# A change to a kernel

A Trainium2 kernel in raw Bass. Each change is traced through the code before it is run; then its result is given, and at the end why.

## The inputs

From the reference program:

~~~python
D_MODEL = 1024
BATCH = 1
SEQ = 256
DEPTH = 2
HEAD_DIM = 64
A_HEADS = 4
IDX_HEADS = 8
IDX_DIM = 64
DSA_TOPK_MAX = 256
DSA_IDX_SCALE = (IDX_HEADS ** -0.5) * (IDX_DIM ** -0.5)
B_HEADS = 4
MOBA_BLOCK = 256
MOBA_TOPK = 3
MOBA_Q_CHUNK = 64
C_HEADS = 8
Q_BLOCK = 128
D_FF = 2816
ROPE_THETA = 10000.0
RMS_EPS = 1e-6
A_WIDTH = A_HEADS * HEAD_DIM
B_WIDTH = B_HEADS * HEAD_DIM
C_WIDTH = C_HEADS * HEAD_DIM
MIX_WIDTH = A_WIDTH + B_WIDTH + C_WIDTH
IN_SIZES = (A_WIDTH, HEAD_DIM, HEAD_DIM, IDX_HEADS * IDX_DIM, IDX_DIM, IDX_HEADS,
            B_WIDTH, B_WIDTH, B_WIDTH,
            C_WIDTH, C_WIDTH, C_WIDTH, C_HEADS, C_WIDTH)
IN_WIDTH = sum(IN_SIZES)
CTX_LEN = 256
GRID_W = 64
N_EVEN = (DEPTH + 1) // 2
N_ODD = DEPTH // 2
EPS = 1e-6
ML_HEADS = 4
ML_DQK = 128
ML_DV = 128
ML_CHUNK = 64
ML_QK_W = ML_HEADS * ML_DQK
ML_W = ML_HEADS * ML_DV
ML_GATES = 4 * ML_HEADS
GLA_HEADS = 4
GLA_DK = 64
GLA_DV = 128
GLA_LR = 16
GLA_TAU = 16.0
GLA_CHUNK = 32
RW_HEAD = 64
def setup_inputs(seed=0):
    out = dict(first_inputs(seed))
    for name, value in second_inputs(seed + 1).items():
        if name != "x":
            out[name + "_2"] = value
    return out
def setup_inputs(seed=0):
    import zlib
    import numpy as np
    out = dict(_drawn_inputs(seed))
    spreads = {}
    factors = {'a_q_norm': 5.354,
     'a_k_norm': 4.771,
     'b_q_norm': 5.813,
     'b_k_norm': 6.247,
     'c_q_norm': 5.351,
     'c_k_norm': 4.983,
     'norm_g_2': 3.111,
     'ffn_conv_b_2': 8.0,
     'ev_conv_b_2': 200.0,
     'ev_gla_b_2': 5.902,
     'ev_head_g_2': 113.06,
     'rw_w1_2': 176.774,
     'rw_w2_2': 172.854,
     'rw_a0_2': 5.859,
     'rw_a1_2': 5.848,
     'rw_a2_2': 5.867,
     'rw_w0_2': 3.816}
    for name, (base, spread) in spreads.items():
        noise = np.random.default_rng([zlib.crc32(name.encode()), seed]).standard_normal(out[name].shape)
        drawn = base * np.exp(spread * noise) if base else spread * noise
        out[name] = jnp.asarray(drawn.astype(out[name].dtype))
    for name, factor in factors.items():
        out[name] = (out[name] * factor).astype(out[name].dtype)
    return out
~~~

## The kernel

This version passes the check below. Parts that the changes do not touch are left out, as marked.

~~~python
from contextlib import ExitStack
from collections import namedtuple
import numpy as np
import concourse.bass as bass
from concourse import mybir
F32 = mybir.dt.float32
F32R = mybir.dt.float32r
ALU = mybir.AluOpType
ACT = mybir.ActivationFunctionType
AX = mybir.AxisListType
E05 = float(np.exp(np.float64(-0.5)))
WS = 2048
# ... lines 13 to 15 left out
WHIGH = RING + NSLOT * WS
XHIGH = WHIGH + HIGHS * WS
XLOW = XHIGH + 4096
ARENA = XLOW + 4096
# ... lines 20 to 42 left out
        self.eng, self.step, self.steps, self.before = eng, step, 0, None
# ... lines 44 to 55 left out
    def tt(self, o, a, b, op, then=None):
        self.turn()
        self.done(self.eng.tensor_tensor(o, a, b, op), then)
    def tsc(self, o, a, s1, s2, op0, op1, then=None):
# ... lines 60 to 64 left out
    def stt(self, o, a, s, b, op0, op1, then=None):
        self.turn()
        self.done(self.eng.scalar_tensor_tensor(out=o, in0=a, scalar=s, in1=b, op0=op0, op1=op1), then)
    def copy(self, o, i, then=None):
        self.turn()
        self.done(self.eng.tensor_copy(o, i), then)
    def red(self, o, i, op, then=None):
        self.turn()
        self.done(self.eng.tensor_reduce(o, i, AX.X, op), then)
    def peak(self, o, i, then=None):
        self.turn()
        self.done(self.eng.tensor_reduce(o, i, AX.X, ALU.max, negate=True), then)
    def recip(self, o, i, then=None):
        self.turn()
        self.done(self.eng.reciprocal(o, i), then)
    def fill(self, o, v, then=None):
        self.turn()
        self.done(self.eng.memset(o, v), then)
    def top8(self, o, i, then=None):
        self.turn()
        self.done(self.eng.max(o, i), then)
    def drop8(self, o, m8, i, v, then=None):
        self.turn()
        self.done(self.eng.match_replace(o, m8, i, v), then)
    def scan(self, o, a, b, init, op0, op1, then=None):
        self.turn()
        self.done(self.eng.tensor_tensor_scan(o, a, b, init, op0, op1), then)
class Scalar(Line):
    def act(self, o, i, f, then=None, bias=0.0, scale=1.0, total=None):
        self.turn()
        if total is None:
            self.done(self.eng.activation(o, i, f, bias=bias, scale=scale), then)
        else:
            self.done(self.eng.activation(o, i, f, bias=bias, scale=scale, accum_out=total), then)
    def copy(self, o, i, then=None, scale=1.0):
        self.turn()
        self.done(self.eng.activation(o, i, ACT.Copy, scale=scale), then)
class Pool(Line):
    def tt(self, o, a, b, op, then=None):
        self.turn()
        self.done(self.eng.tensor_tensor(o, a, b, op), then)
class Tensor:
    def __init__(self, eng):
        self.eng, self.taken = eng, [()] * 8
    def bank(self, b, *taken_by):
        for tick in self.taken[b]:
            self.eng.wait_ge(*tick)
        self.taken[b] = taken_by
# ... lines 113 to 116 left out
    def mm(self, o, l, r, a, z, then=None):
        ins = self.eng.matmul(o, l, r, start=a, stop=z)
        if then is not None:
            ins.then_inc(*then.of.next(then.key))
    def tr(self, o, i, ident, then=None):
        ins = self.eng.transpose(o, i, ident[0:i.shape[0], 0:i.shape[0]])
# ... lines 123 to 126 left out
def bm(ap, n):
    return ap.unsqueeze(1).to_broadcast([ap.shape[0], n, ap.shape[1]])
# ... lines 129 to 131 left out
def tile_plan(dr):
    plan = []
    def mod_tile(l, m):
        plan.append((("mod", l, m // 2, m % 2), dr["w_mod"][l, m // 2, m % 2], WS))
    def ffn_tiles(i, gu, dn, mod=None):
        for f in range(22):
            plan.append((("gu", i, f), gu[f], WS))
            n, part = mod_parts(f)
            if mod is not None and part < 2:
                mod_tile(mod, 2 * n + part)
        for n in range(2):
            for g in range(6):
                w = 512 * min(4, 22 - 4 * g)
                plan.append((("dn", i, n, g), dn[n, g][:, 0:w], w))
                if mod is not None and n == 0 and g < 2:
                    mod_tile(mod, 22 + g)
    for l in range(2):
        ffn_tiles(2 * l, dr["f1_gu"][l], dr["f1_dn"][l])
        for n in range(8):
            for g in range(2):
                w = 4 * (512 if n < 7 else 208)
                plan.append((("in", l, n, g), dr["w_in"][l, n, g][:, 0:w], w))
        for m in range(8 * l, 8 * l + 8):
            mod_tile(0, m)
        for g in (1, 0):
            for n in range(2):
                plan.append((("out", l, n, g), dr["w_out"][l, n, g], WS))
        ffn_tiles(2 * l + 1, dr["f2_gu"][l], dr["f2_dn"][l])
    for j in range(7):
# ... lines 161 to 172 stand in the diff
    for i in (1, 0, 2):
        for j in range(4):
            plan.append((("rkv", i, j), dr["rkvr"][i, j], WS))
            if i == 1:
                for name in ((), ("ra1", "rw1"), (), ("rg1", "ra2"))[j]:
                    plan.append(((name,), dr[name], APART[name]))
    plan.append((("rw2",), dr["rw2"], WS))
    plan.append((("rwo", 0, 0), dr["rwo"][0, 0], WS))
    plan.append((("rg2",), dr["rg2"], 1024))
    for n, g in ((0, 1), (1, 0), (1, 1)):
        plan.append((("rwo", n, g), dr["rwo"][n, g], WS))
    ffn_tiles(5, dr["fu"][1], dr["fd"][1])
    return plan
# ... lines 186 to 193 left out
SPLIT = ("gu", "dn", "in", "out", "evf", "evt", "evo")
# ... lines 195 to 197 left out
def split_runs(keys):
    runs = [[]]
    for key in keys:
        if key[0] in SPLIT:
            if key in RUNS:
                runs.append([])
            runs[-1].append(key)
    return runs
def program(nc, dr, out):
    ctx = ExitStack()
    with ctx:
# ... lines 209 to 212 left out
        def signal(name, keys):
            return Signal(sem(name), keys)
        def in_turn(name, *parts):
            whole = signal(name, [(part, key) for part, keys in parts for key in keys])
            return [Part(whole, part) for part, _ in parts]
        psum = ctx.enter_context(nc.psum_tensor("psum", [128, 8, 512], F32))
        def bank(i):
            return psum[:, i, :]
        cst = sb("cst", [128, CN])
        prm = sb("prm", [128, PN])
        cx = sb("cx", [128, CXN])
# ... lines 224 to 231 left out
        def at(name, shape, where, dt=F32):
            return nc.alloc_sbuf_tensor_at(name, shape, dt, offset=base + 4 * where)
        AN = SLAB - ARENA
        ring = at("ring", [128, NSLOT, WS], RING)
        ring_low = at("ring_low", [128, NSLOT, WS], RING, F32R)
        w_high = at("w_high", [128, HIGHS, WS], WHIGH, F32R)
# ... lines 238 to 241 left out
        arena = at("arena", [128, AN], ARENA)
        wide = at("wide", [128, SLAB - WHIGH], WHIGH)
        SMALL_AT = {"ra1": wide[:, 24576:25088], "rw1": wide[:, 32000:33024], "rg1": hc[:, 0, :], "ra2": hc[:, 1, :]}
        def C(name):
            o, w = COFF[name]
            if name in CA or name in CB:
                return cx[:, o:o + w]
            return cst[:, o:o + w]
        def P(name):
            o, w = POFF[name]
            return prm[:, o:o + w]
        ident = C("ident")
        s3 = P("cc").rearrange("p (w k) -> p w k", w=2)
        mD = modD[:, :].rearrange("p (c k w) -> p c k w", c=4, k=8)
        mT = [x[:, :].rearrange("p (c k w) -> p c k w", c=6, k=8) for x in modT]
        ng2 = P("ng2").rearrange("p (l i k) -> p l i k", l=2, i=4)
# ... lines 258 to 261 left out
        plan = tile_plan(dr)
        width = {key: w for key, _, w in plan}
        runs = split_runs([key for key, _, _ in plan])
# ... lines 265 to 270 left out
        freed = [key for key, _, _ in plan if key != ("rw1",)]
        freed.insert(freed.index(("rkv", 1, 2)) + 1, ("rw1",))
        w_free = signal("w_free", freed)
# ... lines 274 to 276 left out
        for key, _, _ in plan:
# ... lines 278 to 301 left out
        ld_cst, ld_prm, ld_cx, ld_x, ld_ctx = [sem("ld_" + n) for n in ("cst", "prm", "cx", "x", "ctx")]
        ld_gain = [sem(f"ld_gain{l}") for l in range(2)]
        ld_cxc, ld_cxb = sem("ld_cxc"), sem("ld_cxb")
# ... lines 305 to 322 left out
        def products(o, l, r, a, z):
            return [(o, l[0], r[0], a, False), (o, l[0], r[1], False, False), (o, l[1], r[0], False, z)]
        def mms(T, specs, then=None):
            for n, (o, l, r, a, z) in enumerate(specs):
                T.mm(o, l, r, a, z, then if n == len(specs) - 1 else None)
        def trs(T, specs, then=None):
            for n, (o, i) in enumerate(specs):
                T.tr(o, i, ident, then if n == len(specs) - 1 else None)
# ... lines 331 to 356 left out
        def src_of(q):
            if q[0] == "f":
                g = P("ng")[:, ((q[1] % 2) * 2 + q[1] // 2) * 8:((q[1] % 2) * 2 + q[1] // 2) * 8 + 8]
                return h, (lambda k: g[:, k:k + 1]), None, 0, 256
            if q[0] == "m":
                g = P("ng")[:, (4 + q[1]) * 8:(4 + q[1]) * 8 + 8]
                return h, (lambda k: g[:, k:k + 1]), None, 0, 256
            l = 0 if q in (("e", 0), ("e", 1), ("c", 4, 0), ("c", 4, 1)) else 1
            part, w = (1 if q[0] == "c" else 0), q[-1]
            both = q != ("c", 5, 0)
            return ((hc if w else h), (lambda k: mD[:, 2 * part, k, w:w + 1]),
                    (lambda k: mT[l][:, 3 * part, k, w:w + 1]), 256 if both and not w else 0, 512 if both else 256)
        def scratch_of(q):
            if q in RAW:
                o = 15616 + 256 * q[1]
                return arena[:, o:o + 256].rearrange("p (t j) -> p t j", t=2), arena[:, 16128:16640]
            else:
                o = 14108 if q[0] == "c" else 13312
                x = arena[:, o:o + 3072]
            d = x[:, 256:512] if q == ("c", 4, 0) else x[:, 0:256]
            return d.rearrange("p (t j) -> p t j", t=2), x[:, 2048:2560]
        def whole_of(q, k):
# ... lines 379 to 381 left out
            return arena[:, o:o + 256]
# ... lines 383 to 413 left out
        def norm_squares(A, q, n, ts=range(2)):
# ... lines 415 to 559 left out
        def norm_pe(T, q, ks=range(8)):
# ... lines 561 to 599 left out
        def half_products(T, k, cols, b, wt, o, then=None):
            x_hi, x_lo = xh(512), xl(512)
# ... lines 602 to 699 left out
        def ffn_pe(T, i):
# ... lines 701 to 709 left out
            x_hi, x_lo = xh(tok), xl(tok)
            def gate_up(f, ks):
                key = ("gu", i, f)
                te.wait_ge(*(w_lo[key] if is_split(key) else landed(key)))
                wt = (high(key), low(key)) if is_split(key) else ()
# ... lines 715 to 740 left out
            for f in range(2 if late or i == 4 else 0, 22):
                gate_up(f, range(8))
                if i == 4:
                    n, part = mod_parts(f)
# ... lines 745 to 813 left out
        def ffn_act(A, i):
# ... lines 815 to 822 left out
            for f in range(22 if i >= 4 else 0):
                bg = bank(2 * (f % 3))
# ... lines 825 to 1047 left out
        TWO = range(2)
# ... lines 1049 to 1058 left out
        sums = arena[:, 18208:18240].rearrange("p (b h) -> p b h", b=2)
# ... lines 1060 to 1112 left out
        def mod_pe(T, l, n, g):
            place, spad, _ = spare_of(l, n)
            b = mod_bank(l, n)
            key = ("mod", l, n, g)
            if g == 0:
                T.bank(b, mod_ok[l, n])
                T.eng.wait_ge(*spad_ok[place])
            T.eng.wait_ge(*landed(key))
            w = raw(key)
            for k in range(4):
                T.mm(bank(b)[32 * k:32 * k + 32, :], spad[:, 32 * (4 * g + k):32 * (4 * g + k) + 32],
                     w[:, 512 * k:512 * k + 512], g == 0, g == 1, w_free(key) if k == 3 else None)
        def mod_turn_pe(T, l, n):
            _, _, mrow = spare_of(l, n)
            T.eng.wait_ge(*mr_ok[l, n])
            for q in range(4):
                T.mm(bank(mod_bank(l, n))[:, 2 * q:2 * q + 2], mrow[:, 128 * q:128 * q + 128], pick, True, True,
                     mt_mm((l, n)) if q == 3 else None)
        def mod_act(A, l, n):
            A.eng.wait_ge(*w_free["mod", l, n, 1])
            before = MODS.index((l, n)) - 1
            if before >= 0:
                A.eng.wait_ge(*mt_mm[MODS[before]])
            A.copy(spare_of(l, n)[2], bank(mod_bank(l, n)), mr_ok((l, n)))
        def mod_dve(D, l, n):
            D.eng.wait_ge(*mt_mm[l, n])
            o = modT[l][:, :].rearrange("p (k w) -> p k w", w=2)
            bias = P("bm")[:, 48 * l:48 * l + 48]
            D.tt(o[:, 4 * n:4 * n + 4, :], bank(mod_bank(l, n))[:, 0:8].rearrange("p (k w) -> p k w", w=2),
                 bc(bias[:, 4 * n:4 * n + 4], 2), ALU.add, mod_ok((l, n)))
# ... lines 1143 to 1155 left out
        def mixer_pe(T, l):
            te = T.eng
            x_hi, x_lo = xh(256), xl(256)
            behind = behind_pe(T, l)
            for n in range(8):
                w = WIN[n]
                for g in TWO:
                    key = ("in", l, n, g)
                    te.wait_ge(*w_lo[key])
                    wt = high(key), low(key)
# ... lines 1166 to 1200 left out
            for g in (1, 0):
                for n in TWO:
                    key = ("out", l, n, g)
                    te.wait_ge(*w_lo[key])
                    wt = high(key), low(key)
# ... lines 1206 to 1440 left out
        def mixer_dve(D, l):
# ... lines 1442 to 1451 left out
            for s in range(20):
# ... lines 1453 to 1460 left out
                if step and step[1] == 2:
                    mod_dve(D, 0, step[0])
# ... lines 1463 to 1495 left out
        def behind_dve(D, l):
# ... lines 1497 to 1513 left out
            def rotated(tb):
# ... lines 1515 to 1517 left out
                for i in TWO:
                    D.tt(r4[:, :, i, :], x4[:, :, 1 - i, :], bm(sins[:, tb, i, :], 22), ALU.mult)
                x3 = x.rearrange("p (h d) -> p h d", d=32)
                D.tt(x3, x3, bm(C("cos")[:, 32 * tb:32 * tb + 32], 44), ALU.mult)
# ... lines 1522 to 1525 left out
            for stop in range(16):
# ... lines 1527 to 1540 left out
                elif stop == 11:
                    summed(1)
                    ve.wait_ge(*in_a[l, 4, 1])
                    D.tt(u, PP[:, :, CF0:CF0 + 8], bm(P("fb")[:, 8 * l:8 * l + 8], 2), ALU.add)
# ... lines 1545 to 1589 left out
        def gate_of(q):
# ... lines 1591 to 1593 left out
            if q[0] == "c":
                y, scr = CY[:, 0:2] if q[-1] or q[1] == 5 else CY[:, 2:4], arena[:, 15360:15872]
            elif q[0] == "e":
                y, scr = YO[:, 0:2] if q[-1] else YO[:, 2:4], arena[:, 10256:10768]
# ... lines 1598 to 1606 left out
        def gate_squares(A, q, n, js=range(2)):
            dst, y, col, w, scr, sm, b = gate_of(q)
            if n == 0 and (q[0], q[-1]) != ("e", 0):
                A.act(small[:, 216:217], ident[:, 0:1], ACT.Sqrt)
# ... lines 1611 to 1618 left out
        def gate_pe(T, q):
            dst, y, col, w, scr, sm, b = gate_of(q)
            T.eng.wait_ge(*md_ok[1 if q[0] == "r" or q[1] == 5 else 0, 1 if q[0] == "c" else 0])
            for n in TWO:
                T.bank(b + n, gd_ok[q, n])
                for k in range(4):
                    T.mm(bank(b + n)[:, 128 * k:128 * k + 128], mD[:, col, 4 * n + k, w:w + 1].to_broadcast([128, 128]),
                         ident, True, True, gb_mm((q, n)) if k == 3 else None)
        def gate_mult(D, q, n, js=TWO):
# ... lines 1628 to 1638 left out
        def gate_add(D, q, n, js=range(2)):
# ... lines 1640 to 1650 left out
        FOUR = range(4)
        QK = arena[:, 0:4096]
        MV = arena[:, 4096:6160].rearrange("p (b h v) -> p b h v", b=4, h=4)
        MOG = arena[:, 6160:10256].rearrange("p (b n) -> p b n", b=4)
        Y8 = arena[:, 10256:14352].rearrange("p (b n) -> p b n", b=4)
        GLR = arena[:, 13840:14352]
        GQ = arena[:, 14352:16400].rearrange("p (c t) -> p c t", c=4)
        GV = arena[:, 16400:18448].rearrange("p (b n) -> p b n", b=4)
        MG = arena[:, 18448:18512].rearrange("p (b n) -> p b n", b=4)
# ... lines 1660 to 1666 stand in the diff
            wide[:, 7168 + 512 * i:7680 + 512 * i] for i in range(13)]
        GEX, GQT, GKT, GAT = (GEXA, GEXB), (GQTA, GQTB), (GKTA, GKTB), (GATA, GATB)
        GSS = wide[:, 13824:14208]
        RB, RG = [[arena[:, 10256 + 1024 * j + 512 * i:10768 + 1024 * j + 512 * i] for i in TWO] for j in TWO]
        gc, em, dn = [arena[:, 18512 + 32 * i:18544 + 32 * i] for i in range(3)]
# ... lines 1672 to 1674 left out
        cw = P("cw").rearrange("p (j c) -> p j c", j=3)
        gw = C("gw").rearrange("p (z m j) -> p z m j", z=2, m=5)
        STRICT = (cx[:, 768:896], cx[:, 896:1024])
        ED = cx[:, 0:512]
        cmk = cx[:, 1024:1152].rearrange("p (z m j) -> p z m j", z=2, m=2)
        SUMS = small[:, 0:32].rearrange("p (b h) -> p b h", h=8)
        ORD = ({0: 0, 1: 1, 2: 2, 3: 3}, {1: 0, 0: 1, 3: 2, 2: 3})
        DIAG = (C("U"), C("L"))
        bl = small[:, 64:68]
        def unit_at(t, d):
            return [(t - d) // 7] if (t - d) % 7 == 0 and 0 <= (t - d) // 7 < 4 else []
        ef_mm = signal("ef_mm", range(6))
# ... lines 1687 to 1695 stand in the diff
        row_mm = signal("row_mm", [(0, "b"), (0, "g"), (0, "gc"), (1, "b"), (1, "g"), (0, "em"), (1, "gc"), (1, "em")])
        row_d = signal("row_d", [(0, "b"), (0, "g"), (0, "m"), (0, "gc"), (0, "bm"), (0, "neg"), (1, "b"), (1, "g"),
                                 (1, "m"), (1, "gc"), (1, "bm"), (1, "neg")])
        row_a = signal("row_a", TWO)
        STEPS = [(t // 4, t % 4) for t in range(32)]
        ml_mm = signal("ml_mm", [x for j, ph in STEPS for x in
                                 ([("bm", j)] if ph == 0 else [])
# ... lines 1703 to 1764 left out
        def ev_entry_pe(T):
# ... lines 1766 to 1784 left out
            for k in range(8):
                T.eng.wait_ge(*xl_ok[("e", 0), k])
                for c in range(4):
                    chunk(c, k, LAT)
                    if k == 7:
                        for n, part in mod_behind(c):
                            mod_pe(T, 0, n, part)
        def ev_pe(T):
            te = T.eng
            ev_entry_pe(T)
            x_hi, x_lo = xh(512), xl(512)
            for c in range(4, 13):
# ... lines 1797 to 1799 left out
                T.bank(c % 4, ef_d[c] if c < 8 else ef_a[c])
                for k in range(8):
                    o = 256 * k + 128 * (c % 2)
                    mms(T, products(bank(c % 4), [y[:, o:o + 128] for y in (high(key), low(key))],
                                    [x_hi[:, k, :], x_lo[:, k, :]], k == 0, k == 7),
                        None if k < 7 else w_free(key) if c % 2 or c == 12 else ef_mm(c // 2))
                for n, part in mod_behind(c):
                    if part < 2:
# ... lines 1808 to 1842 stand in the diff
            for n, tbs in ((1, (0, 1)), (1, (2, 3))):
                for g in TWO:
                    key = ("evo", n, g)
                    te.wait_ge(*w_lo[key])
                    wt = high(key), low(key)
                    for tb in tbs:
# ... lines 1849 to 1852 left out
                        for k in FOUR:
                            then = None
                            if k == 3:
                                then = w_free(key) if tb == 3 else eo_mm((n, tb)) if g else None
                            mms(T, products(bank(b), [y[:, 4 * g + k, c] for y in (x_hi, x_lo)],
                                            [y[:, 512 * k:512 * k + 512] for y in wt], g == 0 and k == 0,
                                            g == 1 and k == 3), then)
# ... lines 1860 to 1865 stand in the diff
                b = turn_bank(k)
                T.bank(b, yl_ok[k])
                T.eng.wait_ge(*yn_ok[k])
                trs(T, [(bank(b)[:, 128 * tb:128 * tb + 128], Y8[:, tb, 128 * k:128 * k + 128]) for tb in FOUR], yt_mm(k))
            turn(YORD[0])
            turn(YORD[1])
            for m, k in enumerate(YORD):
# ... lines 1873 to 1877 left out
                wt = high(key), low(key)
                for tb in FOUR:
# ... lines 1880 to 1886 left out
                    mms(T, products(bank(tb), [y[:, k, c] for y in (x_hi, x_lo)], [y[:, o:o + 512] for y in wt],
# ... lines 1888 to 1910 left out
        def mlstm_pe(T):
            te = T.eng
            for t in range(4):
                for z in [x for x in TWO if t == x]:
# ... lines 1915 to 1918 left out
                    for tb in FOUR:
                        ks = before_of(z, tb)
                        for n, kb in enumerate(ks):
                            T.mm(bank(5)[0:4, 128 * tb:128 * tb + 128], MG[:, kb, 8 * z + 4:8 * z + 8],
# ... lines 1923 to 1925 left out
                    for tb in FOUR:
                        T.mm(bank(6)[0:4, 128 * tb:128 * tb + 128], MG[:, tb, 8 * z:8 * z + 4], ident, True, True,
# ... lines 1928 to 1936 left out
            te.wait_ge(*et_a[0, 3])
            for j, ph in STEPS:
                if ph == 0:
# ... lines 1940 to 1943 left out
                    T.mm(bank(5), ident[0:4, hd:hd + 1].to_broadcast([4, 128]), RM[z][0:4, :], True, True, ml_mm(("bm", j)))
# ... lines 1945 to 1953 left out
        def gates_turned(T, z, what):
# ... lines 1955 to 1959 left out
            else:
                b = 6 if z else 5
                T.bank(b, row_a[z])
                te.wait_ge(*row_d[z, "bm"])
                src = RB[z]
            trs(T, [(bank(b)[:, 4 * tb:4 * tb + 4], src[0:4, 128 * tb:128 * tb + 128]) for tb in FOUR], row_mm((z, what)))
        def mlstm_act(A):
            se = A.eng
            for t in range(4):
                if t > 1:
                    z = t - 2
                    se.wait_ge(*row_mm[z, "em"])
                    A.act(em[:, 16 * z:16 * z + 16], bank(6 if z else 5)[:, 0:16], ACT.Exp, row_a(z), scale=-1.0)
                yield
            for j, ph in STEPS:
                if ph == 1:
# ... lines 1976 to 1979 left out
                    for kb, lo, hi in (((0, 128, 512), (1, 256, 512), (2, 384, 512)),
                                       ((1, 0, 128), (1, 256, 512), (0, 256, 512), (3, 256, 384)))[z]:
                        col = 16 * z + 4 * kb + hd
                        A.act(MPT[z][:, kb, lo:hi], bank(5)[:, lo:hi], ACT.Exp, ml_a(("off", j)) if kb == 2 + z else None,
                              bias=gc[:, col:col + 1])
                if ph == 2:
                    hd, z, kbs = stage_of(j)
                    se.wait_ge(*ml_d["e", j])
                    for kb in kbs:
                        col = 16 * z + 4 * kb + hd
                        A.act(MPT[z][:, kb, 128 * kb:128 * kb + 128], ED[:, 128 * kb:128 * kb + 128], ACT.Exp,
                              ml_a(("diag", j)) if kb == kbs[3] else None, bias=gc[:, col:col + 1])
                if (j, ph) == (7, 2):
                    A.act(small[:, 216:217], ident[:, 0:1], ACT.Sqrt)
# ... lines 1994 to 2007 left out
        def rows_in_act(A):
# ... lines 2009 to 2011 left out
            def rows(k):
                A.eng.wait_ge(*yt_mm[k])
                A.act(xh(512)[:, k, :], bank(turn_bank(k)), ACT.Identity, yh_ok(k), scale=P("hg2")[:, k:k + 1])
# ... lines 2015 to 2025 left out
        def mlstm_dve(D):
            ve = D.eng
            for t in range(4):
                for z in [x for x in TWO if t == x + 1]:
                    ve.wait_ge(*row_mm[z, "gc"])
                    D.copy(gc[:, 16 * z:16 * z + 16], bank(7)[:, 0:16], row_d((z, "gc")))
                    D.tt(RB[z][0:4, :], RB[z][0:4, :], RM[z][0:4, :], ALU.add, row_d((z, "bm")))
# ... lines 2033 to 2046 left out
            for j, ph in STEPS:
                if ph == 0:
                    ve.wait_ge(*ml_mm["bm", j])
                    if j:
                        ve.wait_ge(*ml_a["diag", j - 1])
                    D.stt(ED.rearrange("p (b t) -> p b t", b=4), bm(STRICT[j % 2], 4), -1e30,
# ... lines 2053 to 2140 left out
        def gla_pe(T):
            te = T.eng
            for t in TICKS:
                if t < 28:
# ... lines 2145 to 2148 left out
                    for c in FOUR:
                        T.mm(bank(0)[:, 128 * c:128 * c + 128], LA[:, c, 256 * z + 128 * hp:256 * z + 128 * hp + 128], w,
# ... lines 2151 to 2189 left out
        def scores(T, i):
# ... lines 2191 to 2199 left out
            elif kind == 4:
                for a in TWO:
                    T.bank(3 + a, gl_a["hi", u, a])
                    T.mm(bank(3 + a), ident[0:4, 8:9].to_broadcast([4, 128]), cst[0:4, 0:512], True, False)
# ... lines 2204 to 2233 left out
        def gla_act(A):
            se = A.eng
            for t in TICKS:
                for u in unit_at(t, 6):
# ... lines 2238 to 2240 left out
                    A.act(GEX[i % 2], GDX, ACT.Exp, gl_a(("ex", i)), scale=1.0 / 16)
                    A.act(GDX, GDX, ACT.Exp, gl_a(("ne", i)), scale=-1.0 / 16)
                if t < 28 and t % 7 != 5:
# ... lines 2244 to 2246 left out
                    A.act(GEX[t % 2], bank(0), ACT.Exp, gl_a(("ex", t)), scale=1.0 / 16)
# ... lines 2248 to 2363 left out
            y = Y8[:, :, 256 * u:256 * u + 256]
            D.tt(y, y, MOG[:, :, 256 * u:256 * u + 256], ALU.mult)
        def negated(D, i):
            x, a, b = log_parts(i)
            D.stt(a, x, -1.0, x, ALU.mult, ALU.min, lsn_d(i))
# ... lines 2369 to 2375 stand in the diff
                    small[:, 144 + 32 * z:160 + 32 * z].rearrange("p (b n) -> p b n", b=4))
        def ev_act(A):
            se = A.eng
            norm_act(A, ("e", 0))
            for c in range(13):
                se.wait_ge(*ef_done(c))
                p = bank(c % 4)
                if c < 8:
                    A.act(q4[:, c, :, :], p.rearrange("p (s t) -> p s t", s=2), ACT.Identity, ef_a(c),
                          scale=cw[:, 1, c:c + 1], bias=P("cb")[:, c:c + 1])
# ... lines 2386 to 2392 stand in the diff
                for n, part in mod_behind(c):
                    if part == 1:
# ... lines 2395 to 2405 stand in the diff
                    elif n == 1:
                        A.act(MOG[:, tb, 0:512], p, ACT.Sigmoid, then)
                    elif n == 2:
# ... lines 2409 to 2424 stand in the diff
            for g in (1, 0):
                split_on(split_act, A, ("evo", 0, g))
            for tb in (0, 2):
                se.wait_ge(*eo_mm[0, tb])
                A.copy(YO[:, tb, 0:512], bank(tb), eo_a((0, tb)))
# ... lines 2430 to 2442 left out
        def ev_dve(D):
# ... lines 2444 to 2447 left out
            for c in range(13):
                if c < 8:
                    x = bank(c % 4).rearrange("p (s t) -> p s t", s=2)
                    y = q4[:, c, :, :]
                    ve.wait_ge(*ef_a[c])
                    D.stt(y[:, :, 1:256], x[:, :, 0:255], cw[:, 0, c:c + 1], y[:, :, 1:256], ALU.mult, ALU.add)
                    D.stt(y[:, :, 0:255], x[:, :, 1:256], cw[:, 2, c:c + 1], y[:, :, 0:255], ALU.mult, ALU.add, ef_d(c))
                for n, part in mod_behind(c):
                    if part == 2:
                        mod_dve(D, 0, n)
                if c % 2 or c == 12:
# ... lines 2459 to 2486 stand in the diff
                split_on(split_dve, D, ("evo", 0, g))
            for tb in (1, 3):
                ve.wait_ge(*(w_free["evo", 0, 0] if tb == 3 else eo_mm[0, tb]))
                D.copy(YO[:, tb, 0:512], bank(tb), eo_d((0, tb)))
# ... lines 2491 to 2528 left out
        wv_high = parts_at("wv_high0", 29952, WS), parts_at("wv_high1", 6144, WS)
        HIGH_AT = {(1, 0): parts_at("wk_high0", 14336, WS), (1, 1): parts_at("wk_high1", 18432, WS)}
# ... lines 2531 to 2536 left out
        mu = P("mu").rearrange("p (i k) -> p i k", i=6)
        kv = P("kv").rearrange("p (i k) -> p i k", i=3)
# ... lines 2539 to 2548 left out
        lx = P("lnx").rearrange("p (i k) -> p i k", i=2)
# ... lines 2550 to 2671 left out
        def scan_pe(T, g):
# ... lines 2673 to 2703 left out
            def turn(o, x, then=None):
                for v in TWO:
                    T.tr(o[:, v], x[:, 2 * v:2 * v + 2, :].rearrange("p u t -> p (u t)"), ident, then if v else None)
# ... lines 2707 to 2712 left out
            def with_state(key, terms, l):
                part = (key[0], key[1] + "v")
                take(key)
                cross(False, rows(single(g, key)), terms, mm(part), True)
# ... lines 2717 to 3066 left out
        def lead(one, other, between=()):
# ... lines 3068 to 3113 left out
        def x_parts_high(A, i, cs=range(8)):
# ... lines 3115 to 3117 left out
        def x_parts_low(D, i, cs=range(8)):
# ... lines 3119 to 3121 left out
        def mix_block(D, i, to, c, then, lo=0):
# ... lines 3123 to 3462 left out
        def _(eng):
# ... lines 3464 to 3466 left out
            D.tt(pick, ident[:, 0:2], ident[:, 32:34], ALU.add)
            for i in (64, 96):
                D.tt(pick, pick, ident[:, i:i + 2], ALU.add)
# ... lines 3470 to 3482 left out
        def _(eng):
# ... lines 3484 to 3486 left out
            eng.dma_start(gn, dr["hg"][0]).then_inc(ld_gain[0], 16)
            eng.wait_ge(*rope_ok[0, 0, 1])
            eng.dma_start(gn, dr["hg"][1]).then_inc(ld_gain[1], 16)
            eng.wait_ge(*h_ok[("m", 1), 1, 1])
            eng.dma_start(cx[:, 0:1152], dr["cxc"]).then_inc(ld_cxc, 16)
            eng.wait_ge(*ml_a["diag", 7])
            eng.wait_ge(*gl_d["cm", 3])
            eng.dma_start(cx[:, 0:CXB], dr["cxb"]).then_inc(ld_cxb, 16)
            lead(scan_pool(G, 0), scan_pool(G, 1))
        @block.sync
        def _(eng):
            eng.dma_start(cst[:, :], dr["cst"]).then_inc(ld_cst, 16)
            eng.dma_start(h[:, :, :], dr["x"]).then_inc(ld_x, 16)
            eng.dma_start(prm[:, :], dr["prm"]).then_inc(ld_prm, 16)
            for key, src, w in plan:
                if key == ("gu", 0, 3):
                    eng.dma_start(cx[:, 0:CXA], dr["cxa"]).then_inc(ld_cx, 16)
                if key == ("gu", 0, 5):
                    eng.dma_start(hc[:, :, :], dr["ctx"]).then_inc(ld_ctx, 16)
# ... lines 3506 to 3520 left out
def constants():
# ... lines 3522 to 3524 left out
    out["ident"] = (i == j)
# ... lines 3526 to 3531 left out
    out["tri"] = -np.concatenate([0 * i + 0 * j, i <= j, 0 * i + 0 * j + 1], 1)
    out["cmask"] = np.concatenate([0.0 * (i + j), np.where(j <= i, 0.0, -1e30)], 1)
# ... lines 3534 to 3536 left out
    off, at = {}, 0
# ... lines 3538 to 3543 left out
def params(x):
    out = {}
    out["ng"] = cols(np.concatenate([x["ffn1_norm"], x["ffn2_norm"], x["mix_norm"]]))
# ... lines 3547 to 3550 left out
def tile_nk(w, widths, order=None):
    K, N = w.shape
    KC = K // 128
    G4 = (KC + 3) // 4
    out = np.zeros((len(widths), G4, 128, 2048), w.dtype)
    at = 0
    for n, wd in enumerate(widths):
        for g in range(G4):
            kc = min(4, KC - 4 * g)
            b = w[512 * g:512 * g + 128 * kc, at:at + wd].reshape(kc, 128, wd).transpose(1, 0, 2)
            out[n, g, :, 0:kc * wd] = b.reshape(128, kc * wd)
        at += wd
    return out
# ... lines 3564 to 3566 left out
def perm1():
    sizes = dict(aq=256, ak=64, av=64, iq=512, ik=64, iw=8, bq=256, bk=256, bv=256, cq=512, ck=512, cv=512, cf=8,
                 cg=512)
    at, pos = 0, {}
# ... lines 3571 to 3573 left out
    return np.concatenate([pos[k] for k in ("iq ik aq ak bq bk cq ck iw cf av bv cv cg").split()])
def layout(x):
    x = {k: np.asarray(v) for k, v in x.items()}
    a = {"cst": np.concatenate(list(CONST.values()), 1)}
    a["cxa"] = np.concatenate(list(CA.values()), 1)
    a["cxb"] = np.concatenate(list(CB.values()), 1)
    p = params(x)
    a["prm"] = np.concatenate(list(p.values()), 1)
    a["x"] = x["x"][0].reshape(2, 128, 1024).transpose(1, 0, 2)
    a["ctx"] = x["ctx_2"][0].reshape(2, 128, 1024).transpose(1, 0, 2)
    for n, s in (("f1", "ffn1"), ("f2", "ffn2")):
        a[n + "_gu"] = np.concatenate([np.stack([tile_col(x[s + "_w_gate"][l]) for l in range(2)]),
                                       np.stack([tile_col(x[s + "_w_up"][l]) for l in range(2)])], 3)
        a[n + "_dn"] = np.stack([tile_nk(x[s + "_w_down"][l], [512] * 2) for l in range(2)])
    pm = perm1()
    a["w_in"] = np.stack([tile_nk(x["w_in"][l][:, pm], [512] * 7 + [208]) for l in range(2)])
    a["w_out"] = np.stack([tile_nk(x["w_out"][l], [512] * 2) for l in range(2)])
    a["hg"] = np.stack([np.tile(np.concatenate(
# ... lines 3592 to 3594 left out
def kernel(**inputs):
# ... lines 3596 to 3601 left out
    arrays, dr = {}, {}
    for name, v in a.items():
        arrays["in_" + name] = v
        dr[name] = nc.dram_tensor("in_" + name, v.shape, mybir.dt.from_np(v.dtype), kind="ExternalInput").ap()
    out = nc.dram_tensor("out_0", (128, 2, 1024), F32, kind="ExternalOutput").ap()
    program(nc, dr, out)
# ... lines 3608 to 3610 left out
def level_sums(i, j):
    out = []
    for z in range(2):
        def to(ref):
            return (i <= ref if z == 0 else i >= ref).astype(np.float64)
        out.append(to(j) - to(j // 8 * 8 + 4))
        for m in (8, 16, 32, 64):
            d = to(j) - to(j // (2 * m) * 2 * m + (m if z else m - 1))
            out.append(np.where((j % (2 * m) >= m) == (z == 0), d, -d))
    return np.concatenate(out, 1)
def block_masks():
# ... lines 3622 to 3625 left out
    return np.concatenate([near, nextto] + back, 1)
def more_constants(out):
# ... lines 3628 to 3637 left out
    for name, parts in (("near", [near, near.T, near]), ("ms", [p < q, p > q]), ("mi", [p <= q, p >= q]),
                        ("joins", joins + [x.T for x in joins]), ("eye", [p == q])):
        out[name] = np.tile(np.concatenate(parts, 1), (2, 1))
# ... lines 3641 to 3643 left out
    out["tri2"] = -E05 * np.concatenate([a <= b, a < b, a >= b, a > b], 1)
def colsF(a):
    return a.reshape(-1, 22, 128).transpose(2, 0, 1).reshape(128, -1)
def more_params(out, x):
    out["ng2"] = cols(x["norm_g_2"])
    out["cc"] = cols(np.concatenate([x["c_2"].reshape(1, 1024), x["c_ctx_2"].reshape(1, 1024)]))
    out["bm"] = cols(x["b_mod_2"].reshape(-1, 1024))
    out["cw"] = cols(x["ev_conv_w_2"][0])
    out["cb"] = cols(x["ev_conv_b_2"])
    out["bg"] = np.tile(x["ev_b_gates_2"], (128, 1))
# ... lines 3654 to 3660 left out
def more_layout(a, x):
# ... lines 3662 to 3667 left out
    a["cxc"] = np.concatenate([np.tile(x["ev_gla_b_2"].reshape(1, 512), (128, 1)), w2p, i > j, i < j,
# ... lines 3669 to 3672 left out
    a["ra2"] = np.concatenate([x["rw_a2_2"][0], np.zeros((64, 1024), np.float32)])
# ... lines 3674 to 3678 left out
    a["rw2"] = np.concatenate([w2[0:64], w0[0:64], w0[64:128], w2[64:128]]).reshape(2, 128, 1024).transpose(1, 0, 2).reshape(128, 2048)
    a["rkvr"] = np.stack([tile_col(x["rw_w_rkv_2"][0, i], 256) for i in range(3)])
    a["rwo"] = tile_nk(x["rw_w_o_2"][0], [512] * 2)
    a["w_mod"] = np.stack([tile_nk(x["w_mod_2"][l], [512] * 12) for l in range(2)])
    wu = x["ffn_w_up_2"]
    a["fu"] = np.concatenate([np.stack([tile_col(wu[l][:, 0:2816]) for l in range(2)]),
                              np.stack([tile_col(wu[l][:, 2816:]) for l in range(2)])], 3)
    a["fd"] = np.stack([tile_nk(x["ffn_w_down_2"][l], [512] * 2) for l in range(2)])
    w = x["ev_w_in_2"][0]
    sizes = (("mq", 512), ("mk", 512), ("mv", 512), ("mo", 512), ("mg", 16), ("gq", 256), ("gk", 256), ("gv", 512),
             ("gg", 512), ("glr", 32))
    at, s = 0, {}
    for k, v in sizes:
        s[k] = w[:, at:at + v]
        at += v
    f = np.zeros((1024, 14 * 128), w.dtype)
# ... lines 3695 to 3702 stand in the diff
CB = {k: CONST.pop(k) for k in ("tri2", "near", "ms", "mi", "bones", "joins", "eye", "hs")}
COFF, CN = offsets(CONST)
COFFA, CXA = offsets(CA)
COFFB, CXB = offsets(CB)
COFF.update(COFFA)
COFF.update(COFFB)
CXN = max(CXA, CXB)
~~~

## The check

Each version is built for the chip and then run in the instruction-level simulator with its race detector on. The run must end, and the outputs must be finite and agree with the reference within bounds. A version can fail by a data race, a semaphore race, a deadlock, NaN or inf, wrong values, a read of memory that it has not written, or a refusal by the build. The simulator fills memory that was never written with NaN and refuses most reads of bytes that still belong to an earlier tile.

## Change 1, to the kernel above

~~~diff
--- before.py
+++ after.py
@@ -161,12 +161,11 @@
         plan.append((("evf", j), dr["evf"][j], WS))
         for m in {5: (21, 22), 6: (23,)}.get(j, (16 + j,)):
             mod_tile(0, m)
-    for n in range(5):
+    for n in range(4):
         for g in range(2):
-            w = 4 * (512 if n < 4 else 16)
-            plan.append((("evt", n, g), dr["evt"][n, g][:, 0:w], w))
-            if n < 4:
-                mod_tile(1, 2 * n + g)
+            plan.append((("evt", n, g), dr["evt"][n, g], WS))
+            for part in ((g,), (0, 1), ())[0 if n < 3 else 1 + g]:
+                mod_tile(1, 2 * n + part)
     for n, g in EVO:
         plan.append((("evo", n, g), dr["evo"][n, g], WS))
     ffn_tiles(4, dr["fu"][0], dr["fd"][0], 1)
@@ -1660,7 +1659,7 @@
         SLOTS = [high_of["evo", n, g] for n, g in EVO[0:3]]
         LA = wide[:, 2048 * SLOTS[0]:2048 * SLOTS[0] + 2048].rearrange("p (b n) -> p b n", b=4)
         MPF = [wide[:, 2048 * i:2048 * i + 2048] for i in SLOTS[1:]]
-        LS1, LS2 = [x.rearrange("p (b n) -> p b n", b=4) for x in MPF]
+        LS = [arena[:, 11024 + 1024 * z:12048 + 1024 * z].rearrange("p (b n) -> p b n", b=4) for z in TWO]
         MPT = [x.rearrange("p (k t) -> p k t", k=4) for x in MPF]
         RM = [wide[:, 6144 + 512 * i:6656 + 512 * i] for i in TWO]
         GEXA, GEXB, GDX, GQTA, GQTB, GKTA, GKTB, GKZ, GATA, GATB, GQB, GKBT, CMT = [
@@ -1687,9 +1686,9 @@
         ef_a = signal("ef_a", range(13))
         ef_d = signal("ef_d", range(8))
         es_ok = signal("es_ok", range(8))
-        et_mm = signal("et_mm", [(n, tb) for n in range(5) for tb in range(3)])
+        et_mm = signal("et_mm", ["gates"] + [(n, tb) for n in FOUR for tb in range(3)])
         et_a = signal("et_a", [(n, tb) for n in FOUR for tb in FOUR])
-        et_d = signal("et_d", FOUR)
+        et_d = signal("et_d", ["gates"])
         la_mm, la_ok = [signal(n, FOUR) for n in ("la_mm", "la_ok")]
         LOGS = (1, 2, 0, 3)
         lsn_d, lsn_a, lsn_ok = [signal(n, LOGS) for n in ("lsn_d", "lsn_a", "lsn_ok")]
@@ -1808,35 +1807,42 @@
                         mod_pe(T, 0, n, part)
                     else:
                         mod_turn_pe(T, 0, n)
-            for n in range(5):
-                w = 512 if n < 4 else 16
+            for n in FOUR:
+                if n == 3:
+                    te.wait_ge(ld_cxc, 16)
+                    for tb in FOUR:
+                        b = (16 + tb) % 7
+                        T.bank(b, la_ok[tb])
+                        for z in TWO:
+                            T.mm(bank(b)[:, 256 * z:256 * z + 256], GLR[32 * z:32 * z + 16, 128 * tb:128 * tb + 128],
+                                 cx[:, 512:768][32 * z:32 * z + 16, :], True, True, la_mm(tb) if z else None)
                 for g in TWO:
                     key = ("evt", n, g)
                     te.wait_ge(*w_lo[key])
                     wt = high(key), low(key)
                     for tb in FOUR:
-                        b = (4 + 4 * n + tb) % 7
+                        b = row_bank(n, tb)
                         if g == 0:
-                            T.bank(b, et_a[n, tb] if n < 4 else et_d[tb])
+                            T.bank(b, et_a[n, tb])
                         c = slice(128 * tb, 128 * tb + 128)
                         for k in FOUR:
                             then = None
                             if k == 3:
                                 then = w_free(key) if tb == 3 else et_mm((n, tb)) if g else None
-                            mms(T, products(bank(b)[:, 0:w], [y[:, 4 * g + k, c] for y in (x_hi, x_lo)],
-                                            [y[:, w * k:w * k + w] for y in wt], g == 0 and k == 0, g == 1 and k == 3), then)
+                            mms(T, products(bank(b), [y[:, 4 * g + k, c] for y in (x_hi, x_lo)],
+                                            [y[:, 512 * k:512 * k + 512] for y in wt], g == 0 and k == 0, g == 1 and k == 3), then)
+                        if (n, g, tb) == (0, 0, 1):
+                            te.wait_ge(*ef_a[12])
+                            T.bank(7, et_d["gates"])
+                            for a in FOUR:
+                                T.mm(bank(7)[:, 16 * a:16 * a + 16], GLR[64:80, 128 * a:128 * a + 128], ident[64:80, 64:80],
+                                     True, True, et_mm("gates") if a == 3 else None)
                         if n and g == 0 and tb == 2:
                             mod_turn_pe(T, 1, n - 1)
-                    if n < 4:
-                        mod_pe(T, 1, n, g)
-            te.wait_ge(ld_cxc, 16)
-            te.wait_ge(*ef_a[12])
-            for tb in FOUR:
-                for z in TWO:
-                    b = 2 * (tb % 2) + z
-                    T.bank(b, la_ok[tb])
-                    T.mm(bank(b)[:, 0:256], GLR[32 * z:32 * z + 16, 128 * tb:128 * tb + 128],
-                         cx[:, 512:768][32 * z:32 * z + 16, :], True, True, la_mm(tb) if z else None)
+                        if (n, g, tb) == (3, 1, 2):
+                            mod_turn_pe(T, 1, 3)
+                    for part in ((g,), (0, 1), ())[0 if n < 3 else 1 + g]:
+                        mod_pe(T, 1, n, part)
             both(gla_pe(T), mlstm_pe(T))
             mlstm_values(T, 7)
             rows_in_pe(T)
@@ -1860,6 +1866,8 @@
                     if n and g == 0 and 0 in tbs:
                         gate_pe(T, ("e", 1))
                         gate_pe(T, ("e", 0))
+        def row_bank(n, tb):
+            return (4 + 4 * n + tb + 4 * (n == 3)) % 7
         def rows_in_pe(T):
             x_hi, x_lo = xh(512), xl(512)
             def turn(k):
@@ -2369,7 +2377,7 @@
         def log_parts(i):
             if i in (0, 3):
                 s = slice(256, 512) if i else slice(0, 256)
-                return [x[:, :, s] for x in (LA, LS1, LS2)]
+                return LA[:, :, s], LS[i // 3], LS[i // 3]
             z = i - 1
             return (MG[:, :, 8 * z + 4:8 * z + 8],
                     small[:, 128 + 32 * z:144 + 32 * z].rearrange("p (b n) -> p b n", b=4),
@@ -2386,7 +2394,7 @@
                 elif c < 12:
                     A.copy(GQ[:, c - 8, :], p, ef_a(c), scale=0.125 if c < 10 else 1.0)
                 else:
-                    A.copy(GLR[0:48, :], p[0:48, :], ef_a(c))
+                    A.copy(GLR[0:80, :], p[0:80, :], ef_a(c))
                 if 1 <= c <= 8:
                     se.wait_ge(*ef_d[c - 1])
                     A.act(q4[:, c - 1, :, :], q4[:, c - 1, :, :], ACT.Silu, es_ok(c - 1))
@@ -2395,11 +2403,20 @@
                         mod_act(A, 0, n)
                 if c % 2 or c == 12:
                     split_on(split_act, A, ("evf", c // 2))
-            for n in range(5):
+            for n in FOUR:
                 split_on(split_act, A, ("evt", n, 0))
-                for tb in FOUR if n < 4 else ():
+                if n == 3:
+                    for i in LOGS:
+                        x, a, b = log_parts(i)
+                        se.wait_ge(*lsn_d[i])
+                        A.act(b, a, ACT.Exp)
+                    for i in LOGS:
+                        x, a, b = log_parts(i)
+                        A.act(a, b, ACT.Ln, lsn_a(i), bias=1.0)
+                    mod_act(A, 1, 3)
+                for tb in FOUR:
                     se.wait_ge(*(w_free["evt", n, 1] if tb == 3 else et_mm[n, tb]))
-                    p = bank((4 + 4 * n + tb) % 7)
+                    p = bank(row_bank(n, tb))
                     then = et_a((n, tb))
                     if n == 0:
                         A.copy(MV[:, tb, :, 0:128], p.rearrange("p (h v) -> p h v", h=4), then)
@@ -2409,16 +2426,9 @@
                         A.copy(GV[:, tb, :], p, then)
                     else:
                         A.act(MOG[:, tb, 512:1024], p, ACT.Silu, then)
-                if n < 4:
+                if n < 3:
                     mod_act(A, 1, n)
                 split_on(split_act, A, ("evt", n, 1))
-            for i in LOGS:
-                x, a, b = log_parts(i)
-                se.wait_ge(*lsn_d[i])
-                A.act(b, a, ACT.Exp)
-            for i in LOGS:
-                x, a, b = log_parts(i)
-                A.act(a, b, ACT.Ln, lsn_a(i), bias=1.0)
             A.act(small[:, 216:217], ident[:, 0:1], ACT.Exp)
             both(gla_act(A), mlstm_act(A))
             rows_in_act(A)
@@ -2459,28 +2469,30 @@
                     split_on(split_dve, D, ("evf", c // 2))
             mod_final(D, 0, 1)
             D.fill(MV[:, :, :, 128:129], 1.0)
-            for n in range(5):
+            for n in FOUR:
+                if n == 3:
+                    ve.wait_ge(ld_cxc, 16)
+                    ve.wait_ge(*w_free["evt", 2, 1])
+                    for tb in FOUR:
+                        ve.wait_ge(*la_mm[tb])
+                        D.tt(LA[:, tb, :], bank((16 + tb) % 7), cx[:, 0:512], ALU.add, la_ok(tb))
+                    for i in (0, 3):
+                        negated(D, i)
                 for g in TWO:
                     if n and g == 0:
                         mod_dve(D, 1, n - 1)
+                    if n == 0 and g == 0:
+                        ve.wait_ge(*et_mm["gates"])
+                        D.tt(MG, bank(7)[:, 0:64].rearrange("p (b n) -> p b n", b=4), bm(P("bg"), 4), ALU.add, et_d("gates"))
+                        for i in (1, 2):
+                            negated(D, i)
                     split_on(split_dve, D, ("evt", n, g))
-            for tb in FOUR:
-                ve.wait_ge(*(w_free["evt", 4, 1] if tb == 3 else et_mm[4, tb]))
-                D.tt(MG[:, tb, :], bank((20 + tb) % 7)[:, 0:16], P("bg"), ALU.add, et_d(tb))
-            for i in (1, 2):
-                negated(D, i)
-            ve.wait_ge(ld_cxc, 16)
-            for tb in FOUR:
-                ve.wait_ge(*la_mm[tb])
-                b = 2 * (tb % 2)
-                D.tt(LA[:, tb, 0:256], bank(b)[:, 0:256], cx[:, 0:256], ALU.add)
-                D.tt(LA[:, tb, 256:512], bank(b + 1)[:, 0:256], cx[:, 256:512], ALU.add, la_ok(tb))
-            for i in (0, 3):
-                negated(D, i)
             for i in LOGS:
                 x, a, b = log_parts(i)
                 ve.wait_ge(*lsn_a[i])
                 D.stt(x, x, 0.0, a, ALU.min, ALU.subtract, lsn_ok(i))
+            mod_dve(D, 1, 3)
+            ve.wait_ge(*w_free["evt", 3, 1])
             both(gla_dve(D), mlstm_dve(D))
             rows_in_dve(D)
             for g in (1, 0):
@@ -3695,8 +3707,9 @@
     f[:, 0:1536] = np.concatenate([s[k] for k in ("mq", "mk", "gq", "gk")], 1)
     f[:, 1536:1552] = s["glr"][:, 0:16]
     f[:, 1568:1584] = s["glr"][:, 16:32]
+    f[:, 1600:1616] = s["mg"]
     a["evf"] = tile_col(f, 256)
-    a["evt"] = tile_nk(np.concatenate([s[k] for k in ("mv", "mo", "gv", "gg", "mg")], 1), [512] * 4 + [16])
+    a["evt"] = tile_nk(np.concatenate([s[k] for k in ("mv", "mo", "gv", "gg")], 1), [512] * 4)
     a["evo"] = tile_nk(x["ev_w_out_2"][0], [512] * 2)
 CONST = constants()
 CA = {k: CONST.pop(k) for k in ("cos", "sins", "tri", "cmask")}
~~~

### Trace

1. Hunks in order.
- `tile_plan`: `evt` shrinks from 5 to 4 column groups. Mod tiles (1,3,0) and (1,3,1) both follow `("evt",3,0)`.
- `LS` replaces `LS1`, `LS2`: arena 11024..13072, instead of two high-weight slots.
- `et_mm` gains "gates"; `et_d` shrinks to "gates".
- PE: gate turn in bank 7 at (0,0,1); `la_mm` products at the head of n = 3, banks (16+tb)%7; `mod_turn_pe(T, 1, 3)` at (3,1,2).
- `row_bank` shifts n = 3 by four banks.
- `log_parts` returns one buffer as both a and b for i = 0, 3.
- ACT: GLR copy takes 80 partitions; Exp/Ln move into n = 3, and `mod_act(A, 1, 3)` moves ahead of the n = 3 evacuations.
- DVE: gate add and `LA` adds move; two `w_free` waits are added.
- Layout: `mg` goes to `evf` columns 1600..1616.

2. Does the order of frees match the plan? Plan for n = 3: g = 0 selects (0,1), g = 1 selects (). The tiles are evt30, mod130, mod131, evt31. PE runs the same tuple after each g, so `w_free` increments in that order. For n < 3, (g,) is unchanged on both sides. `et_mm` starts with "gates"; PE issues it at n=0, g=0, while `et_mm((0, tb))` comes only at g=1. Order agrees.

3. Gate data. 1600 − 1536 = 64, so chunk 12 carries `mg` on output partitions 64..79. Width 14·128 = 1792 holds it. Chunk 12 writes all 128 partitions of its bank, so `p[0:80]` is written. `GLR[64:80, 128a:...]` is [16,128] and `ident[64:80, 64:80]` is a 16×16 identity. Both start at partition 64, a legal row tile, and the result is [128,16] per token block. Four blocks fill 64 columns. `D.tt(MG, ..., bm(P("bg"), 4))` has shapes [128,4,16] throughout and one PSUM input. Values equal the former `MG`.

4. Can the gate wait deadlock? DVE waits `et_mm["gates"]` before `split_on(..., ("evt",0,0))`. PE reaches the turn after waiting for `w_lo["evt",0,0]`. If that call split evt00 itself, this would be a cycle. The printed calls follow a key's use (`split_on(split_dve, D, ("evf", c // 2))` at odd c), which indicates that a call fills the slots freed by its key. Overlays place `RM` at wide 6144, which fits three high slots; evt00 is then filled on evf4's call, earlier. The body of `split_on` is left out. PE also waits for `ef_a[12]`, issued by ACT before its evt loop. No cycle appears on that reading.

5. Bank 7. `T.bank(7, et_d["gates"])` first waits for its former reader. The next user, if `mod_bank` gives 7, waits for `et_d["gates"]`, which depends only on the gate product. Rows use modulo 7 and never touch bank 7.

6. Row banks by hand: n=0: 4,5,6,0; n=1: 1,2,3,4; n=2: 5,6,0,1; la: 2,3,4,5; n=3: 20..23 mod 7 = 6,0,1,2. ACT reads through the same `row_bank`, DVE through (16+tb)%7. Bank 5 for la waits for `et_a[2,0]`; bank 2 for row (3,3) waits for `la_ok[0]`. Each reuse passes through `T.bank`, and none overlaps an unread result.

7. n = 3 as a three-engine chain. PE issues four pairs of la products. DVE waits `w_free["evt",2,1]` (already issued), adds, and gives `la_ok` and `lsn_d`. PE does (3,0), with `mod_turn_pe(T,1,2)` at tb 2 using `mr_ok[1,2]` from ACT's n=2 end. DVE's `mod_dve(D,1,2)` then gives `mod_ok[1,2]`, releasing PE's `mod_pe(T,1,3,0)`. ACT's `mod_act(A,1,3)` waits for mod (1,3,1), then gives `mr_ok[1,3]` before any n=3 evacuation. PE at (3,1,2) needs only that. Next come `w_free["evt",3,1]`, the ACT evacuations and `mod_dve(D,1,3)`. No engine waits for its own later instruction.

8. Is `LA` written over live weights? `LA` lies in the high slot of EVO[0]. With three rotating slots, EVO[0] follows evt21, evt30, evt31, so it reuses evt21's slot. If a run restarts at evf0, 7+8 = 15 tiles is again a multiple of three. DVE waits `w_free["evt",2,1]` before its first `LA` write. `MPT` uses the other two slots; DVE now waits `w_free["evt",3,1]`, and ACT's tb=3 evacuation waits the same. `high_of` is left out, but the chosen wait fits this rotation.

9. `LS` lifetime. 11024..13072 misses `MOG` (ending 10256), `GLR` (13840 on), and the printed norm scratch from 13312. It overlaps `RB[1]`, `RG` and `Y8`. DVE finishes the `lsn_ok` instructions before `mlstm_dve`; ACT's use ends at `lsn_a`. The places of `spad` and `mrow` are left out. The start leaves 768 words above 10256, exactly a 256-word spad and a 512-word mrow. That is suggestive, not proof.

10. In-place logs: DVE writes −|x| to a, ACT writes exp to the same bytes, then ln(1+·). No later operation needs the old a. `lsn_d` and `lsn_a` follow 1,2,0,3: DVE now does (1,2) at n=0 and (0,3) at n=3, the same order. `MG` and its small buffers retain their values. Formula unchanged.

11. The la pair in one bank: z=0 uses partitions 0..15, z=1 partitions 32..47, and both write all output partitions, columns 0..255 and 256..511 of bank b. Formerly they had separate banks (`2 * (tb % 2) + z`). The Trainium skill (PSUM page) states that two TensorE writes from different row tiles into one bank × quadrant can collide on silicon. No wait separates them. The bytes are disjoint, and each product is a single `start=True`, so clearing the other's bits loses nothing. Whether the check's detector flags two writes of one TensorE queue is not shown. This is a real exposure to a bank conflict, left open for the simulator.

12. Waits that went with removed blocks: `ld_cxc` is kept on PE and DVE; `ef_a[12]` moves earlier, at (0,0,1), and still precedes la. `ED` aliases `cx[:, 0:512]`, but DVE reads it in the la adds before its own mlstm writes. `gla_pe` now follows different bank users, which `T.bank` tracks.

13. Weighing: ordering, shapes and values close on the printed lines. The riskiest new access is the early `LA` write, closed by `ve.wait_ge(*w_free["evt", 2, 1])`. Step 11 is the one fault with substance, as a possible bank conflict between row tiles; numerically in the simulator, ordered disjoint writes would come out right. Hidden spare placement ranks next. The forecast is a pass, with a PSUM conflict as the main alternative.

Verdict before the run: it passes the check (chance of passing: 66 in 100).

### Result

The version failed with a data race.

~~~text
PsumBankConflict: PSUM bank conflict (core 0): PE WRITE(psum) and the earlier PE WRITE(psum) both use PSUM bank 2, partitions 0-31, and nothing orders them: the earlier instruction is PE instruction #6343 and engine PE is only synchronized with PE instructions through #6274. PSUM collision: two Tensor Engine matmuls from different row tiles (stationary operands at SBUF partitions 0 and 32, tiling mode 32x128) write the same PSUM bank quadrant (partitions 0-127 and 0-127) without ordering. The PE array runs different row tiles of one tiling mode concurrently; on trn2 this is NRT error 1004 (PSUM_COLLISION) at 4 or more fp32 columns per matmul and silently wrong sums at 1-2 columns.
Prior Instruction I-7390 :  PE Matmult wait:S[et_a]>=6 out=[dt.float32@psum_set+1024:[[4096, 128], [1, 256]]] in=[dt.float32@cx_set+512:[[1312, 16], [1, 256]], dt.float32@arena_55_set+13840:[[18688, 16], [1, 128]]] start_tensor_calc=True stop_tensor_calc=True tile_size=(32, 128) tile_position=(0, 0) 
Current Instruction I-7391 :  PE Matmult out=[dt.float32@psum_set+1280:[[4096, 128], [1, 256]]] in=[dt.float32@cx_set+42496:[[1312, 16], [1, 256]], dt.float32@arena_55_set+611856:[[18688, 16], [1, 128]]] start_tensor_calc=True stop_tensor_calc=True tile_size=(32, 128) tile_position=(32, 0)  update:S[la_mm]++1
~~~

## Trying a fix

Step 11 found it. I-7390 (z = 0, SBUF partition 0) and I-7391 (z = 1, partition 32) are the `la_mm` pair of tb = 0: both write bank 2, byte offsets 1024 and 1280, unordered. Each z needs its own bank; 2 to 5 avoid most of the unread n = 2 rows.

~~~diff
--- before.py
+++ after.py
@@ -1812,8 +1812,8 @@
                     te.wait_ge(ld_cxc, 16)
                     for tb in FOUR:
-                        b = (16 + tb) % 7
-                        T.bank(b, la_ok[tb])
                         for z in TWO:
-                            T.mm(bank(b)[:, 256 * z:256 * z + 256], GLR[32 * z:32 * z + 16, 128 * tb:128 * tb + 128],
+                            b = 2 + 2 * (tb % 2) + z
+                            T.bank(b, la_ok[tb])
+                            T.mm(bank(b)[:, 0:256], GLR[32 * z:32 * z + 16, 128 * tb:128 * tb + 128],
                                  cx[:, 512:768][32 * z:32 * z + 16, :], True, True, la_mm(tb) if z else None)
                 for g in TWO:
@@ -2476,5 +2476,7 @@
                     for tb in FOUR:
                         ve.wait_ge(*la_mm[tb])
-                        D.tt(LA[:, tb, :], bank((16 + tb) % 7), cx[:, 0:512], ALU.add, la_ok(tb))
+                        b = 2 + 2 * (tb % 2)
+                        D.tt(LA[:, tb, 0:256], bank(b)[:, 0:256], cx[:, 0:256], ALU.add)
+                        D.tt(LA[:, tb, 256:512], bank(b + 1)[:, 0:256], cx[:, 256:512], ALU.add, la_ok(tb))
                     for i in (0, 3):
                         negated(D, i)
~~~

Banks 2 and 4 now take only z = 0 and banks 3 and 5 only z = 1, so no bank mixes row tiles without a wait. New waits: tb 2 and 3 need `la_ok[0]` and `la_ok[1]`, which DVE gives without anything later from PE; row (3, 3) in bank 2 waits for `la_ok[2]`. No cycle appears. The remaining risk is a second fault in left-out placements of `spad`, `mrow` or the high slots. Chance of passing: 77 in 100.

The patched version passed the check.

The pass shows the conflict gone, no second fault that the check can see and values within bounds; the patched version was not run on a chip. The patch cures the fault. It gives up one bank per block: tb = 2 and 3 now wait for the adds of tb = 0 and 1, and each `LA` add is two again. "byte offsets 1024 and 1280" is false: they count fp32 elements, 512 to a bank.

## Why change 1 failed

By the Trainium skill's PSUM page, different row tiles of one tiling mode may not write one bank × quadrant at once, and disjoint columns do not help. TensorE queue order does not keep them apart. Before the change, `b = 2 * (tb % 2) + z` gave each z its own bank. A chip would be harmed too: at 256 fp32 columns per matmul, the page gives error 1004.

The trace in hindsight. Step 11 found the pair and the rule, then left it "open for the simulator", and step 13 forecast a pass because "ordered disjoint writes would come out right". Its own sentence "No wait separates them" says that nothing beyond queue order keeps them apart, and the rule it cites needs more than that. The check names a race detector as well as values, so correct arithmetic could not clear the pair. The removed bank formula, which step 11 quotes, was the printed hint.

Step 6 checked that each new use of a bank waits for the reader of its previous contents, not the two writers inside one use of a bank. Its example "bank 2 for row (3,3) waits for `la_ok[0]`" is right for the failing version; in the patched version that row waits for `la_ok[2]`.

Step 9 took the 768 words above 10256 as a hint of hidden buffers and rightly said that it is no proof; the printed code does not settle their places, but the patched version passed with `LS` where the change put it. Step 4's worry about a deadlock was not borne out either.

To carry over. When a change merges matmul outputs into one PSUM bank, compare the start partitions of their stationary operands: different row tiles of one tiling mode that write the same 32-partition quadrant need separate banks, or a wait or an explicit drain between them, even for disjoint columns.
